# A change to a kernel

A Trainium2 kernel in raw Bass. Each change is traced through the code before it is run; then its result is given, and at the end why.

## The inputs

From the reference program:

~~~python
D_MODEL = 1024
BATCH = 1
SEQ = 256
DEPTH = 2
CHUNK = 64
WINDOW = 128
WIN_CHUNKS = WINDOW // CHUNK
WIN_KEYS = WIN_CHUNKS * CHUNK
ATTN_WIDTH = D_MODEL // 2
POOL_WIDTH = D_MODEL - ATTN_WIDTH
HEAD_DIM = 64
N_Q_HEADS = ATTN_WIDTH // HEAD_DIM
N_KV_HEADS = 2
Q_PER_KV = N_Q_HEADS // N_KV_HEADS
KV_WIDTH = N_KV_HEADS * HEAD_DIM
POOL_WINDOWS = (2, 4, 8, 16)
N_POOL_GROUPS = len(POOL_WINDOWS)
POOL_GROUP_WIDTH = POOL_WIDTH // N_POOL_GROUPS
IN_WIDTH = ATTN_WIDTH + 2 * KV_WIDTH + POOL_WIDTH
D_FF = 2816
N_EXPERTS = 8
TOP_K = 2
N_DENSE = (DEPTH + 1) // 2
N_MOE = DEPTH // 2
RMS_EPS = 1e-6
kernel_name = "hybrid_swa_sink_pool_moe_sandwich"
_drawn_inputs = setup_inputs
def setup_inputs(seed: int = 0) -> dict:
    key = jax.random.key(seed)
    ks = jax.random.split(key, 20)
    f = jnp.float32
    def nrm(k, shape, fan_in):
        return jax.random.normal(k, shape, f) * (fan_in ** -0.5)
    def gain(k, shape):
        return 1.0 + 0.1 * jax.random.normal(k, shape, f)
    return {
        "x": jax.random.normal(ks[0], (BATCH, SEQ, D_MODEL), f),
        "pre_mix_gain": gain(ks[1], (DEPTH, D_MODEL)),
        "w_in": nrm(ks[2], (DEPTH, D_MODEL, IN_WIDTH), D_MODEL),
        "attn_sinks": jax.random.normal(ks[3], (DEPTH, N_Q_HEADS), f),
        "pool_w": nrm(ks[4], (DEPTH, N_POOL_GROUPS, POOL_GROUP_WIDTH, POOL_GROUP_WIDTH), POOL_GROUP_WIDTH),
        "pool_scale": gain(ks[5], (DEPTH, POOL_WIDTH)),
        "attn_out_gain": gain(ks[6], (DEPTH, ATTN_WIDTH)),
        "pool_out_gain": gain(ks[7], (DEPTH, POOL_WIDTH)),
        "w_out": nrm(ks[8], (DEPTH, D_MODEL, D_MODEL), D_MODEL),
        "post_mix_gain": gain(ks[9], (DEPTH, D_MODEL)),
        "pre_ffn_gain": gain(ks[10], (DEPTH, D_MODEL)),
        "post_ffn_gain": gain(ks[11], (DEPTH, D_MODEL)),
        "dense_w_gate": nrm(ks[12], (N_DENSE, D_MODEL, D_FF), D_MODEL),
        "dense_w_up": nrm(ks[13], (N_DENSE, D_MODEL, D_FF), D_MODEL),
        "dense_w_down": nrm(ks[14], (N_DENSE, D_FF, D_MODEL), D_FF),
        "moe_router": nrm(ks[15], (N_MOE, D_MODEL, N_EXPERTS), D_MODEL),
        "moe_w_gate": nrm(ks[16], (N_MOE, N_EXPERTS, D_MODEL, D_FF), D_MODEL),
        "moe_w_up": nrm(ks[17], (N_MOE, N_EXPERTS, D_MODEL, D_FF), D_MODEL),
        "moe_w_down": nrm(ks[18], (N_MOE, N_EXPERTS, D_FF, D_MODEL), D_FF),
    }
def setup_inputs(seed=0):
    import zlib
    import numpy as np
    out = dict(_drawn_inputs(seed))
    spreads = {}
    factors = {}
    for name, (base, spread) in spreads.items():
        noise = np.random.default_rng([zlib.crc32(name.encode()), seed]).standard_normal(out[name].shape)
        drawn = base * np.exp(spread * noise) if base else spread * noise
        out[name] = __import__('jax').numpy.asarray(drawn.astype(out[name].dtype))
    for name, factor in factors.items():
        out[name] = (out[name] * factor).astype(out[name].dtype)
    return out
~~~

## The kernel

This version passes the check below. Parts that the changes do not touch are left out, as marked.

~~~python
from contextlib import ExitStack
import concourse.bass as bass
from concourse import mybir
F32 = mybir.dt.float32
F32R = mybir.dt.float32r
I32 = mybir.dt.int32
ACT = mybir.ActivationFunctionType
ALU = mybir.AluOpType
AX = mybir.AxisListType
P = 128
EPS = 1e-6
CHUNK = 64
# ... lines 13 to 18 left out
PRE_MIX, POOL, ATTN, POST_MIX, PRE_FFN, POST_FFN = range(6)
T_MIX, T_OUT, T_FFN = range(3)
# ... lines 21 to 24 left out
B_KV, B_U, B_Q, B_KT, B_POOLED, B_POOL_OUT = (0, 2), (1, 0), (3, 7), 6, (1, 0), 1
# ... lines 26 to 28 left out
def build_trunk(nc, x, pre_mix_gain, w_in, attn_sinks, pool_w, pool_scale, attn_out_gain, pool_out_gain, w_out,
                post_mix_gain, pre_ffn_gain, post_ffn_gain, dense_w_gate, dense_w_up, dense_w_down, moe_router,
                moe_w_gate, moe_w_up, moe_w_down, out):
    _, S, D = x.shape
    DEPTH = w_in.shape[0]
    E, _, F = moe_w_gate.shape[1:]
    KT = D // P
    TT = S // P
    FC = 256
    NCH = F // FC
    HALF = D // 2
# ... lines 40 to 42 left out
    W_IN_USES, W_OUT_USES = 3, 2
    MIX_USES = W_IN_USES + W_OUT_USES
    def use_mix(l, n):
        return l * (MIX_USES + NCH) + n
# ... lines 47 to 57 left out
    def norm_id(l, n, t):
        return NORMS.index((l, n, t))
# ... lines 60 to 63 left out
    PIECES = 2 * NCH
    WIDE = 2 * FC
# ... lines 66 to 93 left out
    with ExitStack() as ctx:
        def sb(name, shape, dt=F32, at=ctx):
            return at.enter_context(nc.sbuf_tensor(name, shape, dt))
        def sem(name):
            return ctx.enter_context(nc.semaphore(name))
        raw_gu = sb("raw_gu", [P, 2, KT, 2 * FC])
        raw_d = sb("raw_d", [P, 2, 2, D])
        hi_gu = sb("hi_gu", [P, 2, KT, 2 * FC], F32R)
        lo_gu = sb("lo_gu", [P, 2, KT, 2 * FC], F32R)
# ... lines 103 to 196 left out
        before = sb("before", [P, P], F32R)
# ... lines 198 to 208 left out
        slot = sb("slot", [P, 2, TT, E + 1])
# ... lines 210 to 220 left out
        def down_split(hi_not_lo, q, r):
            if in_gate_up_slot(q, r):
                at = flat_piece(hi_gu if hi_not_lo else lo_gu, piece_slot(q, PIECES + r - (NCH - 2)))
# ... lines 224 to 229 left out
        flat_ht_hi = ht_hi[:].rearrange("p k s -> p (k s)")
        flat_ht_lo = ht_lo[:].rearrange("p k s -> p (k s)")
        ps = ctx.enter_context(nc.psum_tensor("ps", [P, 8, 512], F32))
        def banks(b, n):
# ... lines 234 to 244 stand in the diff
        raw_turned = sem("raw_turned")
        raw_hi_done = sem("raw_hi_done")
        raw_lo_done = sem("raw_lo_done")
        scales_spread = sem("scales_spread")
# ... lines 249 to 256 left out
        gu_hi_done = sem("gu_hi_done")
        gu_lo_done = sem("gu_lo_done")
# ... lines 259 to 380 left out
        def piece(parity, h, columns=None):
            if columns is None:
                return (slice(None), parity, slice(h * KT // 2, (h + 1) * KT // 2))
            return (slice(None), parity, slice(None), slice(columns, columns + FC))
# ... lines 385 to 387 left out
        M_KV, M_U0, M_Q0, M_Q1, M_U1A, M_U1B, M_OUT0A, M_OUT0B, M_OUT1A, M_OUT1B = range(2 * MIX_USES)
        def mix_piece(l, m):
            slot, h = use_mix(l, m // 2) % 2, m % 2
            if m < M_U1A:
                return slot, h, (slice(None), slot, slice(None), slice(h * FC, (h + 1) * FC))
# ... lines 393 to 400 stand in the diff
            def free_piece(use, h):
                if not (isinstance(use, int) and use < 2):
                    sp.wait_ge(gu_lo_done, use * 2 + (h - 3))
            W_IN_COLUMNS = {M_KV: HALF, M_U0: HALF + 2 * P, M_Q0: 0, M_Q1: FC, M_U1A: HALF + 4 * P, M_U1B: HALF + 4 * P}
            def load_mix(l, m):
                slot, h, _ = mix_piece(l, m)
                base = 2 * use_mix(l, 0)
                if m in (M_KV, M_U0):
                    free = base - 2
# ... lines 410 to 416 stand in the diff
                    free = mix_count(l, M_U1B)
                if free > 0:
                    sp.wait_ge(gu_lo_done, free)
                k0, kn = (0, KT) if m < M_U1A else (h * KT // 2, KT // 2)
                if m < M_U1A:
                    to, c0, n = slice(h * FC, (h + 1) * FC), W_IN_COLUMNS[m], FC
                elif m < M_OUT0A:
                    to, c0, n = slice(0, FC), W_IN_COLUMNS[m], FC
# ... lines 425 to 432 stand in the diff
                    k0, kn = KT // 2, KT // 2
                for k in (k0, k0 + kn // 2):
                    sp.dma_start(raw_gu[:, slot, k:k + kn // 2, to],
                                 w[k * P:(k + kn // 2) * P, c0:c0 + n].rearrange("(k p) n -> p k n", p=P)
                                 ).then_inc(gu_loaded[slot][h], 16)
            def load_gate_up(w_gate, w_up, use, parity, cols, after_mix=False):
                for h in range(2):
                    free_piece(use, 1 if after_mix else h)
                    k0 = h * KT // 2
                    for n, w in enumerate((w_gate, w_up)):
                        sp.dma_start(raw_gu[:, parity, k0:k0 + KT // 2, n * FC:(n + 1) * FC],
# ... lines 444 to 451 left out
            def load_network(w_gate, w_up, w_down, use0, load_next):
                def gate_up(c, m=None):
                    c_at = c if m is None else m * 2 + c
                    load_gate_up(w_gate, w_up, use0 + c_at, (use0 + c) % 2, bass.ds(c_at * FC, FC), after_mix=c == 1)
                def down(c, m=None):
                    c_at = c if m is None else m * 2 + c
                    free_down(c_at)
                    load_down(w_down, bass.ds(c_at * FC, FC), c % 2)
# ... lines 460 to 475 left out
            def load_piece(i, q, e, j):
                n = piece_of(i, q, j) + PIECE0
                slot = piece_slot(q, j)
                if isinstance(n, int) and n < PIECE0 + 4:
                    sp.wait_ge(gu_lo_done, n - n % 2 - 2)
                else:
                    sp.wait_ge(gu_lo_done, n - 3)
                if j < PIECES - 2:
                    k0, kn, c0 = (j % 4) * 2, 2, (j // 4) * WIDE
                else:
                    k0, kn, c0 = (j - (PIECES - 2)) * KT // 2, KT // 2, F - FC
                cn = 4 * FC // kn
                to = flat_piece(raw_gu, slot).rearrange("p (k w c) -> p k w c", k=kn, w=2)
                for part, w in enumerate((moe_w_gate, moe_w_up)):
                    sp.dma_start(to[:, :, part, :], expert_rows(w, e)[k0 * P:(k0 + kn) * P, c0:c0 + cn]
                                 .rearrange("(k p) n -> p k n", p=P)).then_inc(gu_loaded[slot // 2][slot % 2], 16)
            def load_expert(i, q, e, after):
                for r in range(NCH):
                    if (q, r) != (0, 0):
                        free_down(down_of(i, q, r))
                        load_down(expert_rows(moe_w_down, e), slice(r * FC, (r + 1) * FC), down_slot(q, r))
                    for j in (2 * r + 7, 2 * r + 8):
                        if j < PIECES:
                            load_piece(i, q, e, j)
                        elif after is not None:
                            load_piece(i, q + 1, after, j - PIECES)
            for n in range(2):
                cols = slice(n * HALF, (n + 1) * HALF)
# ... lines 504 to 510 stand in the diff
            def load_first_mix():
                load_mix(1, M_KV)
                load_mix(1, M_U0)
            load_network(dense_w_gate[0], dense_w_up[0], dense_w_down[0], u, load_first_mix)
            for m in range(M_Q0, 2 * MIX_USES):
# ... lines 516 to 519 left out
            load_down(expert_rows(moe_w_down, 0), slice(0, FC), down_slot(0, 0))
# ... lines 521 to 525 left out
            count = sp.value_load(overflow[0:1, 0:1], min_val=0, max_val=S)
# ... lines 527 to 546 left out
        def _(pool):
            def load_gain(n):
# ... lines 549 to 557 left out
                if what == ATTN:
                    pool.dma_start(gains[s][:, 0:HALF], wide(attn_out_gain)).then_inc(gain_loaded[s], 16)
                    pool.dma_start(gains[s][:, HALF:D], wide(pool_out_gain)).then_inc(gain_loaded[s], 16)
                elif what == POOL:
                    pool.dma_start(gains[s][:, 0:HALF], wide(pool_scale)).then_inc(gain_loaded[s], 16)
# ... lines 563 to 592 left out
            pool.memset(eps[:], EPS).then_inc(const_made, 1)
            pool.wait_ge(const_made, 2)
            pool.affine_select(out=ident[:], in_=ident[:], compare_op=ALU.not_equal, fill=1.0, base=0,
                               pattern=[[-1, P]], channel_multiplier=1).then_inc(const_made, 1)
            pool.iota(recip_count[:], pattern=[[0, NG], [1, PAD]], base=1, channel_multiplier=0,
# ... lines 598 to 607 stand in the diff
            for n in (2, 3):
                load_gain(n)
            pool.wait_ge(pool_mm, TT)
            pool.dma_start(pool_w_sb[:], pool_w[1].rearrange("g c d -> c g d")).then_inc(pool_w_loaded, 16)
# ... lines 612 to 639 left out
            def gather(to, table, index):
                return pool.indirect_dma_start(to, None, table, bass.IndirectOffsetOnAxis(ap=index, axis=0))
# ... lines 642 to 657 left out
            for t in range(TT):
                gather(acc[:, t, :], y_dram[:, :], back_row[:, 1, t:t + 1]).then_inc(early_loaded, 16)
            for t in range(TT):
                gather(rows[:, t, :], y_dram[:, :], back_row[:, 0, t:t + 1]).then_inc(early_loaded, 16)
# ... lines 662 to 670 stand in the diff
                act.wait_ge(gu_loaded[parity][h], level)
                act.wait_ge(gu_used, c - 1)
                at = piece(parity, h, columns)
                act.copy(hi_gu[at], raw_gu[at]).then_inc(gu_hi_done, 1)
            def split_half(m, half):
                slot, h, _ = mix_piece(0, m)
# ... lines 677 to 682 stand in the diff
                    act.copy(hi_gu[at], raw_gu[at]).then_inc(gu_hi_done, 1)
            def split_mix(l, m):
                slot, h, at = mix_piece(l, m)
                act.wait_ge(gu_loaded[slot][h], 32 * (use_mix(l, m // 2) // 2 + 1))
                if m in (M_Q0, M_Q1) and l:
                    act.wait_ge(d_used, NCH)
                elif m in (M_U1A, M_U1B):
                    act.wait_ge(kv_mm, TT * (l + 1))
                elif m in (M_OUT0A, M_OUT0B):
                    act.wait_ge(q_mm, 2 * (l + 1))
                elif m in (M_OUT1A, M_OUT1B):
                    act.wait_ge(u_mm, 2 * TT * (l + 1))
                act.copy(hi_gu[at], raw_gu[at]).then_inc(gu_hi_done, 1)
            def split_first(l, j):
# ... lines 697 to 703 left out
                act.copy(hi_gu[at], raw_gu[at]).then_inc(gu_hi_done, 1)
# ... lines 705 to 710 left out
            def norm_by_halves(l, n, t, b):
                j = HALVED.index((l, n, t))
                idx = norm_id(l, n, t)
                at = norm_column(idx)
                first, second = (half_sums[:, 2 * j + h:2 * j + h + 1] for h in range(2))
                act.activation(junk_squares[:, 0:HALF], ps[:, b, :], ACT.Square, accum_out=first).then_inc(half_squared, 1)
                act.activation(junk_squares[:, HALF:D], ps[:, b + 1, :], ACT.Square, accum_out=second).then_inc(half_squared, 1)
# ... lines 718 to 721 left out
            def transposed(l, n, t):
                act.wait_ge(tr_done, tr_id(l, n, t) + 1)
                act.copy(xt_hi[:, :, t * P:(t + 1) * P],
                         banks(B_XT[n][t], 2).rearrange("p (k s) -> p k s", k=KT)).then_inc(xt_hi_done, 1)
            def raw_high(l, n, t, h):
                act.wait_ge(gain_cols_ready, 1 if (l, n) == (0, T_MIX) else 2)
                act.wait_ge(raw_turned, 2 * raw_id(l, n, t) + h + 1)
                for k in range(h * 4, h * 4 + 4):
                    at = GAIN_COLS[l, n] + k
                    last = act.activation(xt_hi[:, k, t * P:(t + 1) * P],
                                          ps[:, B_XT[n][t] + h, (k % 4) * P:(k % 4 + 1) * P], ACT.Copy,
                                          scale=gain_cols[:, at:at + 1])
                last.then_inc(raw_hi_done, 1)
            def scale_of(idx):
                act.wait_ge(rstd_done, idx + 1)
                at = norm_column(idx)
                return rstd[:, at]
            def copy_kv(l, t):
                act.wait_ge(kv_mm, TT * l + t + 1)
                r = scale_of(norm_id(l, PRE_MIX, t))
                act.activation(k_rows[:, t, :, :, :], ps[:, B_KV[t], 0:P].rearrange("p (g a d) -> p g a d", g=2, a=1)
                               .broadcast_to([P, 2, 2, HEAD_DIM]), ACT.Copy, scale=r).then_inc(kv_copied, 1)
                act.activation(v_rows[:, t, :, 0:HEAD_DIM], ps[:, B_KV[t], P:2 * P].rearrange("p (g d) -> p g d", g=2),
                               ACT.Copy, scale=r).then_inc(kv_copied, 1)
            def copy_u(l, t):
                act.wait_ge(u_mm, 2 * TT * l + U_ORDER.index((1, t)) + 1)
                act.wait_ge(attn_const_made, 1)
                act.activation(u_rows[:, t, :], ps[:, B_U[t], :], ACT.Copy, scale=scale_of(norm_id(l, PRE_MIX, t))
                               ).then_inc(u_copied, 1)
            def copy_pooled(l, t):
                act.wait_ge(pooled_mm, TT * l + t + 1)
                act.copy(pooled_t[:, t, :, :], ps[:, B_POOLED[t], :].rearrange("p (g s) -> p g s", g=NG)
# ... lines 754 to 762 left out
            def copy_probs(l, t):
                act.wait_ge(probs_turned, TT * l + t + 1)
                b0, n = ((B_SCORES0, 1), (B_SCORES1[0], 2))[t]
                act.copy(probs[t][:, 0:4, :], banks(b0, n).rearrange("p (h k) -> p h k", h=4)
                         ).then_inc(probs_copied_a, 1)
            def head_norm(l, n, t):
# ... lines 769 to 772 left out
                c0 = HALF if n == POOL else 0
                norm(norm_id(l, n, t), rows[:, t, c0:c0 + HALF], junk[:], HALF)
            def pre_mix(l, t):
                if l:
                    act.wait_ge(x_updated, TT * (2 * l - 1) + t + 1)
                elif t:
                    act.wait_ge(x1_loaded, 16)
                else:
                    for n in range(2):
                        act.wait_ge(x0_loaded[n], 16)
                norm(norm_id(l, PRE_MIX, t), x_res[:, t, :], rows[:, t, :], D)
            def post_mix(l, t):
# ... lines 785 to 787 left out
                else:
                    norm(norm_id(l, POST_MIX, t), banks(B_OUT[t], 2), rows[:, t, :], D)
            def pre_ffn(l, t):
                act.wait_ge(x_updated, TT * 2 * l + t + 1)
                norm(norm_id(l, PRE_FFN, t), x_res[:, t, :], rows[:, t, :], D)
            def post_ffn(t):
                act.wait_ge(*((ffn_tile0, 1) if t == 0 else (d_used, NCH)))
                norm_by_halves(0, POST_FFN, t, B_Y + 2 * t)
# ... lines 796 to 812 stand in the diff
                    raw_high(l, T_MIX, 0, 0)
                    raw_high(l, T_MIX, 0, 1)
                    post_ffn(1)
                    split_mix(l, M_Q0)
                    raw_high(l, T_MIX, 1, 0)
                    raw_high(l, T_MIX, 1, 1)
# ... lines 819 to 826 stand in the diff
                act.copy(scale_rows[:], ps[:, B_SCALES, 0:S]).then_inc(scales_copied, 1)
                if l == 0:
                    act.copy(gain_cols[:, 2 * KT:3 * KT], ps[:, B_SCALES, S:S + KT]).then_inc(gain_cols_ready, 1)
                act.wait_ge(k_turned, l + 1)
                act.copy(k_t[:], ps[:, B_KT, :].rearrange("p (g s) -> p g s", g=2)).then_inc(k_copied, 1)
                split_mix(l, M_OUT0A)
                copy_u(l, 0)
                split_mix(l, M_OUT0B)
# ... lines 835 to 846 left out
                split_mix(l, M_OUT1A)
                head_norm(l, POOL, 1)
                head_norm(l, ATTN, 1)
                split_mix(l, M_OUT1B)
                transposed(l, T_OUT, 1)
                post_mix(l, 0)
                if l == 0:
                    pre_ffn(l, 0)
                    raw_high(l, T_FFN, 0, 0)
                    raw_high(l, T_FFN, 0, 1)
# ... lines 857 to 861 left out
                    raw_high(l, T_FFN, 1, 0)
                    raw_high(l, T_FFN, 1, 1)
# ... lines 864 to 867 left out
                act.copy(router[:, :, 0, :], router_raw[:]).then_inc(router_hi_done, 1)
# ... lines 869 to 877 left out
            def first_silu(idx):
# ... lines 879 to 882 left out
                act.activation(silu[:, place, :], ps[:, FIRST_BANKS[idx], 0:FC], ACT.Silu,
                               scale=scale_of(norm_id(0, PRE_FFN, t))).then_inc(silu_done, 1)
            def network():
                def split_d(c, m):
# ... lines 887 to 890 left out
                    for k in range(2):
                        act.copy(hi_d[:, k, :], raw_d[:, c % 2, k, :]).then_inc(d_hi_done, 1)
                def turn(chunk, to=ht_hi):
                    act.wait_ge(h_turned, chunk + 1)
                    act.copy(to[:], ps[:, B_TP, :].rearrange("p (k s) -> p k s", k=2)).then_inc(ht_hi_done, 1)
# ... lines 896 to 904 left out
                def step(c, use, chunk, m=None):
# ... lines 906 to 913 left out
                    for t in range(TT):
# ... lines 915 to 921 left out
                        act.activation(silu[:, t, :], ps[:, B_GU + t, 0:FC], ACT.Silu,
                                       scale=scale_of(norm_id(0, PRE_FFN, t))).then_inc(silu_done, 1)
                def tail(chunk):
                    act.wait_ge(d_loaded[chunk % 2], 16 * (chunk // 2 + 1))
                    act.wait_ge(gu_used, NCH)
                    for k in range(2):
                        act.copy(last_down(hi_gu, k), raw_d[:, chunk % 2, k, :]).then_inc(d_hi_done, 1)
# ... lines 929 to 934 left out
            def split_piece(i, q, j):
# ... lines 936 to 942 left out
                act.copy(flat_piece(hi_gu, slot), flat_piece(raw_gu, slot)).then_inc(gu_hi_done, 1)
            def split_down(i, q, r):
# ... lines 945 to 950 left out
                for k in range(2):
                    act.copy(down_split(True, q, r)[:, k, :], raw_d[:, b, k, :]).then_inc(d_hi_done, 1)
            def hidden_hi(i, q, c):
# ... lines 954 to 956 left out
                act.copy(flat_ht_hi[:, 0:w], ps[:, B_HT, 0:w]).then_inc(ht_hi_done, 1)
# ... lines 958 to 970 left out
            def copy_y(i, q):
# ... lines 972 to 975 left out
                act.copy(y_sb[:], banks(B_Y, 2)).then_inc(y_copied, 1)
# ... lines 977 to 1000 left out
            def experts():
# ... lines 1002 to 1006 left out
                act.copy(onehot_last[:], ps[:, B_TP, 0:S]).then_inc(last_copied, 1)
# ... lines 1008 to 1039 left out
            def overflow_experts():
                act.wait_ge(last_lo_done, 2)
                act.copy(spare[:, 2:3], eps[:, 0:1]).then_inc(y_copied, 1)
                with act.Fori(0, E // 2) as i:
                    for q in (E, E + 1):
                        e = i * 2 + (q - E)
                        act.wait_ge(rows_picked, e + 1)
                        act.copy(picked[:], banks(B_HT, 2)).then_inc(picked_copied, 1)
# ... lines 1048 to 1059 left out
                        act.copy(y_sb[:], banks(B_Y, 2)).then_inc(y_copied, 1)
# ... lines 1061 to 1080 left out
        def _(pe):
# ... lines 1082 to 1091 left out
            def warm(times):
                zeros = hi_gu[:, 1, KT - 1, :]
# ... lines 1094 to 1099 left out
            def turn_raw(l, n, t, between=None):
                first = (l, n) == (0, T_MIX)
                if not first:
                    pe.wait_ge(x_half_updated, raw_id(l, n, t) - 1)
                elif t:
                    pe.wait_ge(x1_loaded, 16)
                for k in range(KT):
                    if between and k == KT // 2:
                        between()
                    if not first and k == KT // 2:
                        pe.wait_ge(x_updated, TT * (2 * l - (n == T_MIX)) + t + 1)
# ... lines 1111 to 1118 left out
            def spread_scales(l):
                if l == 0:
                    pe.wait_ge(ffn_rows_loaded, 16)
                    pe.transpose(ps[:, B_SCALES, S:S + KT], gain_rows[0:KT, 1, :], ident[0:KT, 0:KT])
                pe.wait_ge(rstd_done, norm_id(l, PRE_MIX, TT - 1) + 1)
                for t in range(TT):
                    r = rstd[:, norm_column(norm_id(l, PRE_MIX, t))]
                    last = pe.transpose(ps[:, B_SCALES, t * P:(t + 1) * P], r.broadcast_to([P, P]), ident[:])
                last.then_inc(scales_spread, 1)
            def tokens_times(l, slot, c0, t, o, ready):
                a = slice(t * P, (t + 1) * P)
                for k in range(KT):
                    ready(k)
# ... lines 1132 to 1145 stand in the diff
                def ready(k):
# ... lines 1147 to 1153 stand in the diff
                def ready(k):
                    if between and k == KT // 2:
                        between()
                    if (n, t) == (0, 0) and k % (KT // 2) == 0:
                        weights_ready(l, M_U0, k)
# ... lines 1159 to 1167 stand in the diff
                for g in range(2):
                    for t in range(TT):
                        last = pe.transpose(ps[:, B_KT, g * S + t * P:g * S + (t + 1) * P],
                                            k_rows[:, t, g, :, :].rearrange("p a d -> p (a d)"), ident[:])
# ... lines 1172 to 1177 left out
            def score_products(l, t):
                keys = (slice(0, P), slice(CHUNK, S))[t]
# ... lines 1180 to 1221 left out
            def out_products(l, t, n, after):
                slot = use_mix(l, W_IN_USES + n) % 2
                a = slice(t * P, (t + 1) * P)
                for k in range(KT):
                    if t == 0 and k % (KT // 2) == 0:
                        pe.wait_ge(gu_lo_done, mix_count(l, M_OUT0A + 2 * n + k // (KT // 2)))
                    last = mm3(ps[:, B_OUT[t] + n, :], xt_hi[:, k, a], xt_lo[:, k, a], hi_gu[:, slot, k, :],
                               lo_gu[:, slot, k, :], k == 0, k == KT - 1)
                    if k == KT - 1:
                        if n == 1:
                            last.then_inc(out_mm, 1)
                        elif t == 1:
# ... lines 1234 to 1238 left out
            def mixing(l):
                if l == 0:
                    pe.wait_ge(zeros_warm, 1)
                    warm(4)
                    turn_raw(l, T_MIX, 0, turn_gains)
# ... lines 1244 to 1255 stand in the diff
                pe.wait_ge(gu_lo_done, mix_count(l, M_U1B))
                u(l, 1, 0)
                pe.wait_ge(attn_const_made, 1)
                pe.wait_ge(masks_made, 4 + NG + 4 + 2 * NG)
# ... lines 1260 to 1315 left out
            def all_piece(j, t, between=None):
                hi, lo = flat_piece(hi_gu, piece_slot(0, j)), flat_piece(lo_gu, piece_slot(0, j))
                a = slice(t * P, (t + 1) * P)
                pe.wait_ge(gu_lo_done, piece_of(0, 0, j) + (PIECE0 + 1))
# ... lines 1320 to 1361 left out
            def network():
                def gate_up(use, parity, chunk, t, before_second, first=None):
# ... lines 1364 to 1367 left out
                    for k in range(KT):
# ... lines 1369 to 1374 left out
                        if t == 0 and k % (KT // 2) == 0:
                            pe.wait_ge(gu_lo_done, use * 2 + (1 if k == 0 else 2))
                        a = slice(t * P, (t + 1) * P)
                        last = mm3(ps[:, bank, :], xt_hi[:, k, a], xt_lo[:, k, a], hi_gu[:, parity, k, :],
                                   lo_gu[:, parity, k, :], k == 0, k == KT - 1)
                    last.then_inc(gu_tile0 if t < TT - 1 else gu_used, 1)
                def turn(chunk):
                    pe.wait_ge(h_done, hidden_id(chunk, TT - 1) + 1)
                    if not (isinstance(chunk, int) and chunk == 0):
                        pe.wait_ge(ht_lo_done, chunk)
                    for t in range(TT):
                        for k in range(2):
# ... lines 1387 to 1399 stand in the diff
                                   c == 0 and k == 0, ended and k == 1)
                    return last
                def down(c, chunk):
                    for k in range(2):
                        for t in range(TT):
                            last = down_part(c, chunk, t, k)
                    last.then_inc(d_used, 1)
                def last_downs():
                    c = NCH - 2
# ... lines 1409 to 1417 stand in the diff
                    down_part(c + 1, c + 1, 1, 1).then_inc(d_used, 1)
                def turn_first(t):
                    pe.wait_ge(h_done, 1 + 2 * t)
                    for k in range(2):
                        c0 = k * TT * P + t * P
                        last = pe.transpose(ps[:, B_TP, c0:c0 + P], hidden[:, 1, k * P:(k + 1) * P], ident[:])
# ... lines 1424 to 1439 left out
            def gate_up_piece(i, q, j):
                n = piece_of(i, q, j)
                slot = piece_slot(q, j)
                hi, lo = flat_piece(hi_gu, slot), flat_piece(lo_gu, slot)
# ... lines 1444 to 1449 left out
                pe.wait_ge(gu_lo_done, n + (PIECE0 + 1))
# ... lines 1451 to 1457 left out
                else:
                    for k in range(KT // 2):
                        kt = (j - (PIECES - 2)) * KT // 2 + k
                        at = slice(k * 2 * FC, (k + 1) * 2 * FC)
# ... lines 1462 to 1597 left out
            count = pe.value_load(overflow[0:1, 0:1], min_val=0, max_val=S)
# ... lines 1599 to 1601 left out
        def _(dve):
# ... lines 1603 to 1607 left out
            def split_gu(use, parity, h, columns=None):
                dve.wait_ge(gu_hi_done, use * 2 + (h + 1))
                at = piece(parity, h, columns)
                dve.tensor_tensor(lo_gu[at], raw_gu[at], hi_gu[at].bitcast(F32), ALU.subtract
                                  ).then_inc(gu_lo_done, 1)
            def split_mix(l, m):
                dve.wait_ge(gu_hi_done, mix_count(l, m))
                at = mix_piece(l, m)[2]
                dve.tensor_tensor(lo_gu[at], raw_gu[at], hi_gu[at].bitcast(F32), ALU.subtract
                                  ).then_inc(gu_lo_done, 1)
            def split_half(m, half):
# ... lines 1619 to 1625 stand in the diff
                                  ).then_inc(first_lo if half == 0 else gu_lo_done, 1)
            def raw_low(l, n, t, h):
                dve.wait_ge(raw_hi_done, 2 * raw_id(l, n, t) + h + 1)
                for k in range(h * 4, h * 4 + 4):
                    at = GAIN_COLS[l, n] + k
                    dve.scalar_tensor_tensor(xt_lo[:, k, t * P:(t + 1) * P],
                                             ps[:, B_XT[n][t] + h, (k % 4) * P:(k % 4 + 1) * P], gain_cols[:, at:at + 1],
                                             xt_hi[:, k, t * P:(t + 1) * P].bitcast(F32), ALU.mult, ALU.subtract
                                             ).then_inc(raw_lo_done, 1)
            def copy_q(l, n):
                dve.wait_ge(q_mm, 2 * l + n + 1)
                dve.wait_ge(scales_copied, l + 1)
                dve.tensor_tensor(q_t[:, 2 * n:2 * n + 2, :], ps[:, B_Q[n], :].rearrange("p (m s) -> p m s", m=2),
                                  scale_rows[:].rearrange("p (a s) -> p a s", a=1).broadcast_to([P, 2, S]), ALU.mult
# ... lines 1640 to 1645 left out
            def scale_of(idx):
                at = norm_column(idx)
                dve.wait_ge(root_done, idx + 1)
                dve.reciprocal(rstd[:, at], root[:, at]).then_inc(rstd_done, 1)
                dve.wait_ge(rstd_done, idx + 1)
                return rstd[:, at]
            def low_part(l, tr, t):
                dve.wait_ge(xt_hi_done, tr_id(l, tr, t) + 1)
                dve.tensor_tensor(xt_lo[:, :, t * P:(t + 1) * P],
                                  banks(B_XT[tr][t], 2).rearrange("p (k s) -> p k s", k=KT),
                                  xt_hi[:, :, t * P:(t + 1) * P].bitcast(F32), ALU.subtract
                                  ).then_inc(xt_lo_done, 1)
            def pre_norm(l, n, t):
                s, fill = gain_of(l, n)
                r = scale_of(norm_id(l, n, t))
# ... lines 1661 to 1663 left out
            def weighted_halves(l, n, t, b):
                s, fill = gain_of(l, n)
                dve.wait_ge(gain_loaded[s], gain_level(s, fill))
                for h in range(2):
                    cols = slice(h * HALF, (h + 1) * HALF)
                    dve.wait_ge(half_squared, 2 * HALVED.index((l, n, t)) + h + 1)
# ... lines 1670 to 1672 left out
            def scaled_sum(l, n, t):
                r = scale_of(norm_id(l, n, t))
# ... lines 1675 to 1688 left out
            def make_constants():
# ... lines 1690 to 1704 left out
                dve.tensor_tensor(means0[:, :, 0:PAD], means0[:, :, 0:PAD], own, ALU.subtract
                                  ).then_inc(attn_const_made, 1)
            def attention_max(l, t):
# ... lines 1708 to 1712 left out
                else:
                    for r in range(2):
                        link(dve.tensor_reduce(row_max[:, t, 4 * r:4 * r + 4],
                                               banks(B_SCORES1[r], 2).rearrange("p (s k) -> p s k", k=S)[:, :, CHUNK:S],
# ... lines 1717 to 1721 left out
                dve.tensor_tensor(by(sink_gap), sink, by(top), ALU.subtract).then_inc(gap_ready, 1)
# ... lines 1723 to 1727 left out
            def attention_out(l, t):
# ... lines 1729 to 1734 left out
                dve.tensor_tensor(rows[:, t, 0:HALF].rearrange("p (m r d) -> p m r d", r=2, d=HEAD_DIM),
# ... lines 1736 to 1738 left out
            def pool_out(l, t):
# ... lines 1740 to 1742 left out
                dve.tensor_tensor(rows[:, t, HALF:D], ps[:, B_POOL_OUT, :], gains[s][:, 0:HALF], ALU.mult
                                  ).then_inc(pool_scaled, 1)
            def head_norm(l, n, t):
                s, fill = gain_of(l, ATTN)
                dve.wait_ge(gain_loaded[s], gain_level(s, fill))
                c0 = HALF if n == POOL else 0
                r = scale_of(norm_id(l, n, t))
                ins = dve.scalar_tensor_tensor(rows[:, t, c0:c0 + HALF], rows[:, t, c0:c0 + HALF], r,
                                               gains[s][:, c0:c0 + HALF], ALU.mult, ALU.mult)
                if n == ATTN:
                    ins.then_inc(rows_ready, 1)
                else:
# ... lines 1755 to 1770 stand in the diff
                else:
                    post_halves(0, POST_FFN, 0, B_Y)
# ... lines 1773 to 1781 stand in the diff
                split_mix(l, M_U1A)
                split_mix(l, M_U1B)
                copy_q(l, 0)
                copy_q(l, 1)
                split_mix(l, M_OUT0A)
                attention_max(l, 0)
                split_mix(l, M_OUT0B)
# ... lines 1789 to 1798 left out
                split_mix(l, M_OUT1A)
                head_norm(l, POOL, 1)
                head_norm(l, ATTN, 1)
                split_mix(l, M_OUT1B)
                low_part(l, T_OUT, 1)
                if l == 0:
                    post_halves(l, POST_MIX, 0, B_OUT[0])
                    raw_low(l, T_FFN, 0, 0)
                    raw_low(l, T_FFN, 0, 1)
# ... lines 1808 to 1810 left out
                    scale_of(norm_id(l, PRE_FFN, 0))
                    post_halves(l, POST_MIX, 1, B_OUT[1])
                    split_first(l, 3)
                    raw_low(l, T_FFN, 1, 0)
                    raw_low(l, T_FFN, 1, 1)
                    scale_of(norm_id(l, PRE_FFN, 1))
# ... lines 1817 to 1837 left out
            def network():
                def split_d(c, chunk, between=None):
                    for k in range(2):
# ... lines 1841 to 1846 left out
                        dve.tensor_tensor(lo, raw_d[:, c % 2, k, :], hi.bitcast(F32), ALU.subtract).then_inc(d_lo_done, 1)
                def turn(chunk, hi=ht_hi, lo=ht_lo):
                    dve.wait_ge(ht_hi_done, chunk + 1)
                    dve.tensor_tensor(lo[:], ps[:, B_TP, :].rearrange("p (k s) -> p k s", k=2),
                                      hi[:].bitcast(F32), ALU.subtract).then_inc(ht_lo_done, 1)
# ... lines 1852 to 1900 left out
            def find_slots():
                wide = lambda x: x[:].rearrange("p (t a) -> p t a", a=1).broadcast_to([P, TT, E])
                link(dve.tensor_reduce(best[:], logits[:], AX.X, ALU.max))
                dve.tensor_tensor(gap[:], logits[:], wide(best), ALU.subtract).then_inc(gap_to_best, 1)
# ... lines 1905 to 1959 left out
            def split_piece(i, q, j):
                n = piece_of(i, q, j) + PIECE0
                slot_at = piece_slot(q, j)
                dve.wait_ge(gu_hi_done, n + 1)
                dve.tensor_tensor(flat_piece(lo_gu, slot_at), flat_piece(raw_gu, slot_at),
                                  flat_piece(hi_gu, slot_at).bitcast(F32), ALU.subtract).then_inc(gu_lo_done, 1)
# ... lines 1966 to 1983 left out
            def gathered_lo(i, q, part):
# ... lines 1985 to 1988 left out
                dve.tensor_tensor(half_of(xt_lo, q % 2)[:, ks, :], ps[:, b, :].rearrange("p (k s) -> p k s", k=4),
                                  half_of(xt_hi, q % 2)[:, ks, :].bitcast(F32), ALU.subtract).then_inc(xg_lo_done, 1)
# ... lines 1991 to 2014 left out
            def experts():
# ... lines 2016 to 2045 left out
                for n in range(2):
                    ks = slice(n * 4, (n + 1) * 4)
                    dve.wait_ge(last_hi_done, n + 1)
                    dve.tensor_tensor(half_of(xt_lo, 0)[:, ks, :], ps[:, B_Y + n, :].rearrange("p (k s) -> p k s", k=4),
                                      half_of(xt_hi, 0)[:, ks, :].bitcast(F32), ALU.subtract).then_inc(last_lo_done, 1)
# ... lines 2051 to 2053 left out
            def finish(idx, total, to, pieces):
# ... lines 2055 to 2059 left out
                dve.wait_ge(gained, idx - norm_id(1, POST_FFN, 0) + 1)
# ... lines 2061 to 2064 left out
            def overflow_experts():
# ... lines 2066 to 2069 left out
                with dve.Fori(0, E // 2) as i:
                    for q in (E, E + 1):
# ... lines 2072 to 2077 left out
                        dve.tensor_tensor(half_of(xt_lo, q % 2), banks(B_HT, 2).rearrange("p (k s) -> p k s", k=KT),
                                          half_of(xt_hi, q % 2).bitcast(F32), ALU.subtract).then_inc(over_lo_done, 1)
                        dve.wait_ge(onehot_turned, e + 1)
                        dve.tensor_copy(onehot_t[:], ps[:, B_HT, 0:S]).then_inc(onehot_t_copied, 1)
# ... lines 2082 to 2095 left out
            dve.memset(hi_gu[:, 1, KT - 1, :].bitcast(F32), 0.0).then_inc(zeros_warm, 1)
# ... lines 2097 to 2133 left out
~~~

## The check

Each version is built for the chip and then run in the instruction-level simulator with its race detector on. The run must end, and the outputs must be finite and agree with the reference within bounds. A version can fail by a data race, a semaphore race, a deadlock, NaN or inf, wrong values, a read of memory that it has not written, or a refusal by the build. The simulator fills memory that was never written with NaN and refuses most reads of bytes that still belong to an earlier tile.

## Change 1, to the kernel above

~~~diff
--- before.py
+++ after.py
@@ -234,11 +234,14 @@
             return ps[:, b:b + n, :].rearrange("p b c -> p (b c)")
         x0_loaded = [sem(f"x0_loaded{n}") for n in range(2)]
         x1_loaded = sem("x1_loaded")
-        first_loaded = [sem(f"first_loaded{m}") for m in range(2)]
+        first_loaded = [sem(f"first_loaded{m}") for m in range(3)]
         first_hi = sem("first_hi")
         first_lo = sem("first_lo")
         mix_rows_loaded = sem("mix_rows_loaded")
         ffn_rows_loaded = sem("ffn_rows_loaded")
+        quarter_loaded = sem("quarter_loaded")
+        quarter_hi = sem("quarter_hi")
+        quarter_lo = sem("quarter_lo")
         gain_cols_turned = sem("gain_cols_turned")
         gain_cols_ready = sem("gain_cols_ready")
         zeros_warm = sem("zeros_warm")
@@ -393,8 +396,12 @@
             if m < M_OUT0A:
                 return slot, h, (slice(None), slot, slice(h * KT // 2, (h + 1) * KT // 2), slice(0, FC))
             return slot, h, (slice(None), slot, slice(h * KT // 2, (h + 1) * KT // 2))
+        FIRST_ORDER = [M_KV, M_Q0, M_U0, M_Q1] + list(range(M_U1A, 2 * MIX_USES))
+        BY_HALVES = (M_KV, M_Q0, M_U0)
         def mix_count(l, m):
-            return 2 * use_mix(l, 0) + m + 1
+            return 2 * use_mix(l, 0) + (FIRST_ORDER.index(m) if l == 0 else m) + 1
+        def quarter(n):
+            return (slice(None), mix_piece(0, M_KV)[0], slice(n * KT // 4, (n + 1) * KT // 4), slice(0, FC))
         block = ctx.enter_context(nc.Block())
         @block.sync
         def _(sp):
@@ -410,7 +417,7 @@
                 elif m in (M_Q0, M_Q1):
                     free = base
                 elif m in (M_U1A, M_U1B):
-                    free = mix_count(l, M_U0)
+                    free = mix_count(l, M_KV if l == 0 else M_U0)
                 elif m in (M_OUT0A, M_OUT0B):
                     free = mix_count(l, M_Q1)
                 else:
@@ -425,8 +432,8 @@
                 else:
                     to, c0, n = slice(0, WIDE), (m - M_OUT0A) // 2 * WIDE, WIDE
                 w = w_in[l] if m < M_OUT0A else w_out[l]
-                if l == 0 and m in (M_KV, M_U0):
-                    if m == M_U0:
+                if l == 0 and m in BY_HALVES:
+                    if m != M_KV:
                         sp.dma_start(raw_gu[:, slot, 0:KT // 2, to],
                                      w[0:KT // 2 * P, c0:c0 + n].rearrange("(k p) n -> p k n", p=P)
                                      ).then_inc(first_loaded[m], 16)
@@ -504,7 +511,7 @@
                 sp.dma_start(x_res[:, 0, cols], x[0, 0:P, cols]).then_inc(x0_loaded[n], 16)
             load_mix(0, M_KV)
             sp.dma_start(x_res[:, 1, :], x[0, P:2 * P, :]).then_inc(x1_loaded, 16)
-            for m in range(M_U0, 2 * MIX_USES):
+            for m in FIRST_ORDER[1:]:
                 load_mix(0, m)
             u = use_ffn(0)
             load_gate_up(dense_w_gate[0], dense_w_up[0], u, u % 2, slice(0, FC), after_mix=True)
@@ -598,10 +605,10 @@
                       allow_small_or_imprecise_dtypes=True).then_inc(const_made, 1)
             make_masks()
             make_zeros(0)
+            pool.wait_ge(gu_hi_done, 3)
             pool.dma_start(sinks[:].rearrange("p l h -> p (l h)"),
                            attn_sinks.rearrange("(a l) h -> a (l h)", a=1).broadcast_to([P, DEPTH * N_HEADS])
                            ).then_inc(sinks_loaded, 16)
-            pool.wait_ge(gu_hi_done, 3)
             for n in (0, 1):
                 load_gain(n)
             pool.dma_start(pool_w_sb[:], pool_w[0].rearrange("g c d -> c g d")).then_inc(pool_w_loaded, 16)
@@ -662,9 +669,10 @@
         @block.scalar
         def _(act):
             act.dma_start(gain_rows[:, 0, :], pre_mix_gain.rearrange("l (k p) -> (l k) p", p=P)).then_inc(mix_rows_loaded, 16)
-            act.dma_start(raw_gu[:, mix_piece(0, M_KV)[0], 0:KT // 2, 0:FC],
-                          w_in[0][0:KT // 2 * P, HALF:HALF + FC].rearrange("(k p) n -> p k n", p=P)
-                          ).then_inc(first_loaded[M_KV], 16)
+            for k, loaded in ((0, quarter_loaded), (KT // 4, first_loaded[M_KV])):
+                act.dma_start(raw_gu[:, mix_piece(0, M_KV)[0], k:k + KT // 4, 0:FC],
+                              w_in[0][k * P:(k + KT // 4) * P, HALF:HALF + FC].rearrange("(k p) n -> p k n", p=P)
+                              ).then_inc(loaded, 16)
             act.dma_start(gain_rows[0:KT, 1, :], pre_ffn_gain[0:1, :].rearrange("l (k p) -> (l k) p", p=P)
                           ).then_inc(ffn_rows_loaded, 16)
             def split_gu(c, use, parity, h, level, columns=None):
@@ -677,6 +685,8 @@
                 at = (slice(None), slot, slice(half * KT // 2, (half + 1) * KT // 2), slice(h * FC, (h + 1) * FC))
                 if half == 0:
                     act.wait_ge(first_loaded[m], 16)
+                    if m == M_KV:
+                        at = quarter(1)
                     act.copy(hi_gu[at], raw_gu[at]).then_inc(first_hi, 1)
                 else:
                     act.wait_ge(gu_loaded[slot][h], 32)
@@ -796,17 +806,22 @@
             def mixing(l):
                 if l == 0:
                     act.activation(spare[:, 1:2], eps[:, 0:1], ACT.Sqrt)
+                    act.wait_ge(quarter_loaded, 16)
+                    act.copy(hi_gu[quarter(0)], raw_gu[quarter(0)]).then_inc(quarter_hi, 1)
+                    raw_high(l, T_MIX, 0, 0)
                     split_half(M_KV, 0)
-                    raw_high(l, T_MIX, 0, 0)
                     split_half(M_KV, 1)
                     raw_high(l, T_MIX, 0, 1)
                     raw_high(l, T_MIX, 1, 0)
                     raw_high(l, T_MIX, 1, 1)
+                    split_half(M_Q0, 0)
+                    split_half(M_Q0, 1)
+                    pre_mix(l, 0)
                     split_half(M_U0, 0)
                     split_half(M_U0, 1)
-                    split_mix(l, M_Q0)
-                    pre_mix(l, 0)
                     pre_mix(l, 1)
+                    copy_kv(l, 0)
+                    copy_kv(l, 1)
                     split_mix(l, M_Q1)
                 else:
                     post_ffn(0)
@@ -819,8 +834,8 @@
                     pre_mix(l, 0)
                     pre_mix(l, 1)
                     split_mix(l, M_Q1)
-                copy_kv(l, 0)
-                copy_kv(l, 1)
+                    copy_kv(l, 0)
+                    copy_kv(l, 1)
                 split_mix(l, M_U1A)
                 split_mix(l, M_U1B)
                 act.wait_ge(scales_spread, l + 1)
@@ -1132,14 +1147,18 @@
                     last = mm3(o, xt_hi[:, k, a], xt_lo[:, k, a], hi_gu[:, slot, k, c0:c0 + FC],
                                lo_gu[:, slot, k, c0:c0 + FC], k == 0, k == KT - 1)
                 return last
-            def cols_times(slot, c0, o):
+            def cols_times(slot, c0, o, ready=None):
                 for k in range(KT):
+                    if ready and k % (KT // 2) == 0:
+                        ready(k)
                     last = mm3(o, hi_gu[:, slot, k, c0:c0 + P], lo_gu[:, slot, k, c0:c0 + P], xt_hi[:, k, :],
                                xt_lo[:, k, :], k == 0, k == KT - 1)
                 return last
             def weights_ready(l, m, k):
-                if l == 0 and m in (M_KV, M_U0) and k < KT // 2:
-                    pe.wait_ge(first_lo, m + 1)
+                if (l, m, k) == (0, M_KV, 0):
+                    pe.wait_ge(quarter_lo, 1)
+                elif l == 0 and m in BY_HALVES and k < KT // 2:
+                    pe.wait_ge(first_lo, BY_HALVES.index(m) + 1)
                 else:
                     pe.wait_ge(gu_lo_done, mix_count(l, m))
             def kv(l, t, between=None):
@@ -1147,7 +1166,7 @@
                     if between and k == KT // 2:
                         between()
                     raw_ready(l, T_MIX, t, k)
-                    if t == 0 and k % (KT // 2) == 0:
+                    if t == 0 and (k % (KT // 2) == 0 or l == 0 and k == KT // 4):
                         weights_ready(l, M_KV, k)
                 tokens_times(l, use_mix(l, 0) % 2, 0, t, ps[:, B_KV[t], 0:FC], ready).then_inc(kv_mm, 1)
             def u(l, n, t, between=None):
@@ -1159,9 +1178,12 @@
                 slot = use_mix(l, 2 * n) % 2
                 tokens_times(l, slot, (FC, 0)[n], t, ps[:, B_U[t], n * FC:(n + 1) * FC], ready).then_inc(u_mm, 1)
             def q(l, n):
-                pe.wait_ge(gu_lo_done, mix_count(l, (M_Q0, M_Q1)[n]))
+                by_halves = (l, n) == (0, 0)
+                if not by_halves:
+                    pe.wait_ge(gu_lo_done, mix_count(l, (M_Q0, M_Q1)[n]))
                 for m in range(2):
-                    last = cols_times(use_mix(l, 1) % 2, n * FC + m * P, ps[:, B_Q[n], m * S:(m + 1) * S])
+                    last = cols_times(use_mix(l, 1) % 2, n * FC + m * P, ps[:, B_Q[n], m * S:(m + 1) * S],
+                                      (lambda k: weights_ready(l, M_Q0, k)) if by_halves and m == 0 else None)
                 last.then_inc(q_mm, 1)
             def turn_keys(l):
                 pe.wait_ge(kv_copied, 2 * TT * (l + 1))
@@ -1244,12 +1266,13 @@
                     warm(4)
                     kv(l, 0, lambda: turn_raw(l, T_MIX, 1))
                     kv(l, 1)
+                    q(l, 0)
                     u(l, 0, 0)
                 else:
                     kv(l, 0)
                     u(l, 0, 0, lambda: turn_raw(l, T_MIX, 1))
                     kv(l, 1)
-                q(l, 0)
+                    q(l, 0)
                 spread_scales(l)
                 turn_keys(l)
                 q(l, 1)
@@ -1387,13 +1410,13 @@
                             c0 = k * TT * P + t * P
                             last = pe.transpose(ps[:, B_TP, c0:c0 + P], hidden[:, t, k * P:(k + 1) * P], ident[:])
                     last.then_inc(h_turned, 1)
-                def down_part(c, chunk, t, k):
+                def down_part(c, chunk, t, k, columns=range(2)):
                     ended = c == NCH - 1
                     hi, lo = (ht_hi_end, ht_lo_end) if ended else (ht_hi, ht_lo)
                     pe.wait_ge(ht_lo_done, chunk + 1)
                     pe.wait_ge(d_lo_done, chunk * 2 + (k + 1))
                     a = slice(t * P, (t + 1) * P)
-                    for n in range(2):
+                    for n in columns:
                         cols = slice(n * 512, (n + 1) * 512)
                         w_hi, w_lo = (last_down(hi_gu, k), last_down(lo_gu, k)) if ended else (hi_d[:, k, :], lo_d[:, k, :])
                         last = mm3(ps[:, B_Y + 2 * t + n, :], hi[:, k, a], lo[:, k, a], w_hi[:, cols], w_lo[:, cols],
@@ -1409,9 +1432,10 @@
                     down_part(c, c, 0, 0)
                     turn(c + 1)
                     down_part(c, c, 0, 1)
-                    down_part(c, c, 1, 0)
+                    down_part(c, c, 1, 0, (0,))
                     down_part(c + 1, c + 1, 0, 0)
                     down_part(c + 1, c + 1, 0, 1).then_inc(ffn_tile0, 1)
+                    down_part(c, c, 1, 0, (1,))
                     down_part(c, c, 1, 1).then_inc(d_used, 1)
                     down_part(c + 1, c + 1, 1, 0)
                     turn_raw(1, T_MIX, 0)
@@ -1619,7 +1643,9 @@
                 slot, h, _ = mix_piece(0, m)
                 at = (slice(None), slot, slice(half * KT // 2, (half + 1) * KT // 2), slice(h * FC, (h + 1) * FC))
                 if half == 0:
-                    dve.wait_ge(first_hi, m + 1)
+                    dve.wait_ge(first_hi, BY_HALVES.index(m) + 1)
+                    if m == M_KV:
+                        at = quarter(1)
                 else:
                     dve.wait_ge(gu_hi_done, mix_count(0, m))
                 dve.tensor_tensor(lo_gu[at], raw_gu[at], hi_gu[at].bitcast(F32), ALU.subtract
@@ -1755,16 +1781,20 @@
                     link(ins)
             def mixing(l):
                 if l == 0:
+                    dve.wait_ge(quarter_hi, 1)
+                    dve.tensor_tensor(lo_gu[quarter(0)], raw_gu[quarter(0)], hi_gu[quarter(0)].bitcast(F32), ALU.subtract
+                                      ).then_inc(quarter_lo, 1)
+                    raw_low(l, T_MIX, 0, 0)
                     split_half(M_KV, 0)
-                    raw_low(l, T_MIX, 0, 0)
                     split_half(M_KV, 1)
                     raw_low(l, T_MIX, 0, 1)
                     raw_low(l, T_MIX, 1, 0)
                     raw_low(l, T_MIX, 1, 1)
+                    split_half(M_Q0, 0)
+                    split_half(M_Q0, 1)
+                    scale_of(norm_id(l, PRE_MIX, 0))
                     split_half(M_U0, 0)
                     split_half(M_U0, 1)
-                    split_mix(l, M_Q0)
-                    scale_of(norm_id(l, PRE_MIX, 0))
                     scale_of(norm_id(l, PRE_MIX, 1))
                     split_mix(l, M_Q1)
                     make_constants()
@@ -1773,9 +1803,9 @@
                     raw_low(l, T_MIX, 0, 0)
                     raw_low(l, T_MIX, 0, 1)
                     post_halves(0, POST_FFN, 1, B_Y + 2)
+                    split_mix(l, M_Q0)
                     raw_low(l, T_MIX, 1, 0)
                     raw_low(l, T_MIX, 1, 1)
-                    split_mix(l, M_Q0)
                     scale_of(norm_id(l, PRE_MIX, 0))
                     scale_of(norm_id(l, PRE_MIX, 1))
                     split_mix(l, M_Q1)
~~~

### Trace

1. Hunks in order.
   - `first_loaded` grows to 3; `quarter_loaded`, `quarter_hi` and `quarter_lo` are new.
   - `FIRST_ORDER`, `BY_HALVES` and `quarter(n)` are new; `mix_count(0, m)` is renumbered.
   - The `free` threshold of `M_U1A`/`M_U1B` at l=0 changes from `M_U0` to `M_KV`.
   - `M_Q0` now loads by halves, and sp loads in `FIRST_ORDER`.
   - pool issues the sinks DMA after `gu_hi_done >= 3`.
   - act loads the first KV half as two quarters; act's `mixing` is reordered and `copy_kv` comes earlier at l=0.
   - pe: `cols_times` takes `ready`, `weights_ready` covers the quarter, and `q(0,0)` goes before `u(0,0,0)`.
   - pe: `down_part` takes `columns`, and `last_downs` is reordered.
   - dve: quarter split, new order at l=0, and `split_mix(M_Q0)` earlier at l=1.

2. Numbers. KT=8, FC=256, MIX_USES=5, and `use_mix(0,n)=n`. From `slot, h = use_mix(l, m // 2) % 2, m % 2`:
   - KV (0,0), U0 (0,1), Q0 (1,0), Q1 (1,1)
   - U1A (0,0), U1B (0,1), OUT0A (1,0), OUT0B (1,1), OUT1A (0,0), OUT1B (0,1)
   
   The new counts at l=0 are KV 1, Q0 2, U0 3, Q1 4, U1A 5, U1B 6, OUT0A 7 and so on. At l=1 they are unchanged.

3. Do the engines follow that numbering? act at l=0 increments `gu_hi_done` in the order KV, Q0, U0, Q1, U1A. dve increments `gu_lo_done` in the same order. The `first_hi` increments are KV 1, Q0 2, U0 3, and dve waits `BY_HALVES.index(m) + 1`, which gives 1, 2, 3. `first_lo` on pe has the same values. The numbering agrees.

4. Quarters. act's DMAs fill k 0:2 on `quarter_loaded` and k 2:4 on `first_loaded[0]`. act copies `quarter(0)` after `quarter_loaded >= 16`, then `quarter(1)` after `first_loaded[0] >= 16`. dve subtracts after `quarter_hi >= 1` and `first_hi >= 1`. In `kv(0,0)`, k=0 waits `quarter_lo >= 1`. k=2 passes the new condition and waits `first_lo >= 1`, and k=4 waits `gu_lo_done >= 1`. Every k from 0 to 7 is written before it is read.

5. Q0 by halves. sp sends k 0:4 on `first_loaded[2]` (three entries exist), then two DMAs at k=4 and k=6 on `gu_loaded[1][0]`, total 32. `split_half(M_Q0, 1)` waits 32. `q(0,0)` with m=0 waits `first_lo >= 2` at k=0 and `gu_lo_done >= 2` at k=4. m=1 comes later on the same engine. OUT0A then brings `gu_loaded[1][0]` to 64, issued after `gu_lo_done >= 4`, which is past Q0's wait.

6. Could the earlier Q0 split overwrite the warm-up zeros `hi_gu[:, 1, KT - 1, :]` while pe reads them? The second Q0 half writes k=7 of slot 1. On act it follows `raw_high(l, T_MIX, 1, 0)`, which waits for tile 1's `raw_turned`. pe turns tile 1 inside `kv(l, 0, ...)`, after `warm(4)`. Matmuls complete in program order, so that wait covers the printed warm call.

7. The lowered `free`, data side. U1A and U1B write `raw_gu` slot 0, columns 0:FC, k 0:4 and 4:8. Those are KV's bytes; U0 lies in columns FC:2*FC. `gu_lo_done >= 1` follows dve's last KV subtract, and dve runs its queue in order, so both quarters were read before it. act's KV copies precede through `quarter_hi`, `first_hi` and `gu_hi_done`. No raw data is overwritten early.

8. The lowered `free`, semaphore side. U0's second half does `.then_inc(gu_loaded[slot][h], 16)` twice on `gu_loaded[0][1]`, up to 32. U1B does the same twice on the same `gu_loaded[0][1]`, up to 64. act's `split_half(M_U0, 1)` waits `gu_loaded[slot][h], 32`. What keeps U1B's increments out of that wait?
   - Before: `free = mix_count(0, M_U0)` = 2, incremented by dve after U0's second half. That came after act's copy and so after act's wait for 32. The sum was unambiguous.
   - After: sp issues Q0, U0 and Q1, then waits `gu_lo_done >= 1`, then issues U1A and U1B. Value 1 says only that KV is split. It says nothing about U0's DMAs or about act's wait.

9. Is there another chain? act reaches U0's wait only after the tile 0 and 1 `raw_high` calls, both Q0 halves and `pre_mix(l, 0)`. sp waits for none of these. OUT0A's wait for 4 comes after U1B has been issued. The loads share sp's queue, but the Trainium skill's DMA page says DMAs are not completion-ordered there, and that two in flight on one semaphore let a wait be met by the later one's early engine increments. Here 32 can be made of, say, 24 from U0 and 8 from U1B. act may then copy U0 rows not yet landed. U1A's increments on `gu_loaded[0][0]` are harmless, because KV's wait for 32 on it had already passed. The fault is confined to `gu_loaded[0][1]`.

10. Deadlock in the new orders? act's `copy_kv(0, 0)` before Q1 needs `kv_mm >= 1` and rstd. The kv products need raw_low of each tile and the KV splits, all earlier on act and dve. rstd needs `pre_mix` on act, which is before `copy_kv`, and dve's `scale_of`, which waits only for root. `copy_kv(0, 1)` is alike. pool's wait for 3 is met by U0's split, which does not use sinks. No cycle appears.

11. PSUM. `q(0,0)` writes bank 3 and u writes bank 1 while act reads banks 0 and 2; these are disjoint. `B_XT` is left out, but q needs every `xt_lo`, so the reads of those banks are behind it.

12. `last_downs`. With c=9, column block 1 of tile 1, k=0 moves after tile 0's last part. It reads `ht_hi` and `hi_d`, while chunk 10 uses `ht_hi_end` and `last_down(...)`. `ffn_tile0` fires when both columns of tile 0 are whole. `d_used` fires on the (c, 1, 1) part, after the moved matmuls. Bank B_Y+3 still gets each addend once. Sums are intact.

13. At l=1, dve's `split_mix(M_Q0)` before `raw_low(l, T_MIX, 1, 0)` matches act's printed order, `post_ffn(1)`, `split_mix(l, M_Q0)`, `raw_high(l, T_MIX, 1, 0)`. This causes no wait loop.

14. Weighing. Everything examined closes except step 8: U0's wait for 32 on `gu_loaded[0][1]` and U1B's increments on it are unordered. Bytes may also be read early, but the ambiguous wait is the first thing met. The forecast is a semaphore race; the remaining doubt is whether the detector counts same-queue DMAs as ordered.

Verdict before the run: it fails with a semaphore race (chance of passing: 15 in 100).

### Result

The version failed with a semaphore race.

~~~text
SemaphoreRace: Activation (I-1818) waits for semaphore $123 gu_loaded0_1 >= 32, which can be met by SP (I-61) (incremented it to 16), SP (I-62) (incremented it to 32) and also by SP (I-69) (incremented it to 48), SP (I-70) (incremented it to 64): on hardware the wait may pass after either.
~~~

## Trying a fix

Steps 8 and 9 found it: `gu_loaded0_1 >= 32` is U0's wait in `split_half`; I-61 and I-62 are U0's two second-half loads, I-69 and I-70 those of U1B. The lowered `free` must cover U0's split again, but only for U1B, because U1A increments `gu_loaded[0][0]`.

~~~diff
--- before.py
+++ after.py
@@ -418,5 +418,5 @@
                     free = base
                 elif m in (M_U1A, M_U1B):
-                    free = mix_count(l, M_KV if l == 0 else M_U0)
+                    free = mix_count(l, M_KV if (l, m) == (0, M_U1A) else M_U0)
                 elif m in (M_OUT0A, M_OUT0B):
                     free = mix_count(l, M_Q1)
~~~

U1B now waits for `gu_lo_done >= 3`, which follows U0's subtract and, through `gu_hi_done`, act's wait for 32. U1A keeps the early threshold 1, past KV's own wait. No loop arises: U0's splits need nothing that sp issues from U1B onward, and `OUT0A` waits for 4 anyway. The remaining risk is a fault hidden in the reordered parts or left-out lines, though the traced counts agree. Chance of passing: 87 in 100.

The patched version passed the check.

The run confirms that holding U1B back until U0 is split removes the reported race, and that no second fault shows; the patched version was not run on a chip. It cures the fault by ordering U1B's increments after Activation's wait. It gives up the early start of U1B's load, while U1A keeps threshold 1. No other printed place needs the mend. The try's "must cover U0's split again" is stricter than the rule: a wait on SP for U0's own loads, `gu_loaded[0][1] >= 32`, before U1B is issued would also order U1B's increments safely, though no run tried it.

## Why change 1 failed

An increment that a wait does not count is safe when it is ordered after that wait, or after the increments that the wait counts; in change 1 U1B's increments have neither order. Before the change U1B had the first order, through VectorE's subtract of U0. On a chip, Activation could copy U0 weights that have not landed.

The trace in hindsight. The forecast before the first run was right. Step 8 decided it, by asking what kept U1B's increments out of U0's wait; step 9 ruled out another chain.

Step 6 speaks of one call in "the printed warm call", but two `warm(4)` calls are printed, one before `turn_raw(l, T_MIX, 0, turn_gains)` and one just before `kv(l, 0, ...)`. Both precede tile 1's turn, so its conclusion holds. Step 9 is false in "sp waits for none of these": SP's wait for `gu_lo_done >= 1` also covers `raw_high(l, T_MIX, 0, 0)`, which Activation runs before its last KV copy. The later `raw_high` calls, the Q0 halves, `pre_mix(l, 0)` and the U0 wait stay uncovered, so its conclusion holds.

The result settles the doubt in step 14: the checker does not count these DMAs on SP's queue as ordered in completion. Step 10 rests partly on the left-out body of `norm`, and step 11 on that of `raw_ready`.

To carry over. When the wait before a DMA is lowered, check its completion semaphore as well as the bytes it overwrites: its increments must be ordered after each wait on that semaphore that does not count them, or after the increments which that wait counts.
